# A change to a kernel

A Trainium2 kernel in raw Bass. Each change is traced through the code before it is run; then its result is given, and at the end why.

## The inputs

From the reference program:

~~~python
D_MODEL = 1024
BATCH = 1
SEQ = 512
DEPTH = 1
CHUNK = 64
Q_BLOCK = 128
ROPE_THETA = 500000.0
EPS = 1e-6
NEG = -1e30
MLA_HEADS = 8
MLA_Q_LORA = 384
MLA_KV_LORA = 256
MLA_NOPE = 64
MLA_ROPE = 32
MLA_V = 64
DSA_HEADS = 8
DSA_HEAD_DIM = 64
DSA_ROT = DSA_HEAD_DIM // 4
IDX_HEADS = 8
IDX_DIM = 64
IDX_ROT = IDX_DIM // 4
DSA_TOPK_MAX = 256
N_GROUPS = 8
EXPERTS_PER_GROUP = 4
N_EXPERTS = N_GROUPS * EXPERTS_PER_GROUP
EXPERT_FF = 256
TOPK_IN_GROUP = 2
IN_SIZES = (
    MLA_Q_LORA,
    MLA_KV_LORA,
    MLA_ROPE,
    DSA_HEADS * DSA_HEAD_DIM,
    DSA_HEADS * DSA_HEAD_DIM,
    DSA_HEADS * DSA_HEAD_DIM,
    IDX_HEADS * IDX_DIM,
    IDX_DIM,
    IDX_HEADS,
    D_MODEL,
    D_MODEL,
)
IN_WIDTH = sum(IN_SIZES)
N_META = 16
CONV_WIDTH = D_MODEL
CONV_KERNEL = 31
RWKV_HEAD = 64
RWKV_HEADS = D_MODEL // RWKV_HEAD
RWKV_WIDTH = RWKV_HEADS * RWKV_HEAD
DECAY_LORA = 64
ICLR_LORA = 64
GATE_LORA = 160
D_FF = 2816
FFN_KERNEL = 3
ALPHA = (2.0 * DEPTH) ** 0.25
def setup_inputs(seed=0):
    out = dict(first_inputs(seed))
    for name, value in second_inputs(seed + 1).items():
        if name != "x":
            out[name + "_2"] = value
    return out
def setup_inputs(seed=0):
    import zlib
    import numpy as np
    out = dict(_drawn_inputs(seed))
    spreads = {}
    factors = {'mla_q_norm_g': 2.944, 'b_router_group': 2.857, 'b_router_expert': 3.609}
    for name, (base, spread) in spreads.items():
        noise = np.random.default_rng([zlib.crc32(name.encode()), seed]).standard_normal(out[name].shape)
        drawn = base * np.exp(spread * noise) if base else spread * noise
        out[name] = __import__('jax').numpy.asarray(drawn.astype(out[name].dtype))
    for name, factor in factors.items():
        out[name] = (out[name] * factor).astype(out[name].dtype)
    return out
~~~

## The kernel

This version passes the check below. Parts that the changes do not touch are left out, as marked.

~~~python
import itertools
from contextlib import ExitStack
import numpy as np
import concourse.bass as bass
from concourse import mybir
F32 = mybir.dt.float32
F32R = mybir.dt.float32r
ALU = mybir.AluOpType
ACT = mybir.ActivationFunctionType
AX = mybir.AxisListType.X
P = 128
D = 1024
KD = D // P
T1 = 512
META = 16
# ... lines 16 to 27 left out
N_EXP, FF = 32, 256
# ... lines 29 to 31 left out
NF = D_FF // P
# ... lines 33 to 48 left out
PAIRS = N_EXP // 2
SLOTS = P // 2
# ... lines 51 to 57 stand in the diff
    ("ln_in_g", 8), ("ln_in_b", 8), ("b_gate", 16), ("conv_dw", 8 * TAPS), ("conv_dw_b", 8),
    ("conv_ln_g", 8), ("conv_ln_b", 8), ("mu", 27), ("w0", 8), ("a0", 8), ("k_k", 8), ("k_a", 8),
# ... lines 60 to 79 left out
C1, N1 = offsets(CONST1)
# ... lines 81 to 85 left out
def shape_constants():
# ... lines 87 to 98 left out
    def rotation(starts, rot):
        half = rot // 2
# ... lines 101 to 209 left out
def program(nc, x_t, slabs, moe_units, params_d, router_bias, const0, const1, const2, meta_rows, final_row, out):
    top = ExitStack()
    with top:
        count = [0]
        first_sems = []
        def sem(name, first=None):
            count[0] += 1
            if first is None:
                return top.enter_context(nc.semaphore(name))
            first_sems.append(nc.alloc_semaphore(name=name))
            return first_sems[-1]
        def sbt(ctx, name, shape, dt=F32):
            return ctx.enter_context(nc.sbuf_tensor(name, shape, dt))
# ... lines 223 to 241 left out
        def k0(name, n=P, at=0):
            return c0[:, C0[name] + at:C0[name] + at + n]
# ... lines 244 to 254 left out
        def load_slabs(sp, name=None):
# ... lines 256 to 335 left out
        class Operand:
# ... lines 337 to 346 left out
            def act(self, act, first=0, end=None):
                for k in range(first, end or self.kt):
# ... lines 349 to 351 left out
                    scaling, func, gain, bias = self.finish
# ... lines 353 to 457 left out
        def normalize(tag, src, dst, kt, t, mean, gain, bias=None, eps=EPS_RMS, func=None, sent=None, left=None, enter=None, split=None):
            centre = bias is not None
            summed, centred, squared, sq_used, rooted, scaled = norm_sems
            b_ = {id(s): norm_base[i] for i, s in enumerate(norm_sems)}
# ... lines 462 to 464 left out
            with ExitStack() as ctx:
                sq = [sbt(ctx, f"{tag}_sq{i}", [P, t]) for i in range(4)]
                std = sbt(ctx, tag + "_std", [P, t])
                rstd = left or sbt(ctx, tag + "_rstd", [P, t])
                with block() as b:
# ... lines 470 to 495 left out
                    def _(act):
# ... lines 497 to 511 left out
                        nc.scalar.activation(fold(std[:, :], t), A(1, t), ACT.Sqrt,
                                             bias=k0("eps", 1, eps)).then_inc(rooted, 1)
# ... lines 514 to 542 left out
                    if sent:
                        @b.sync
                        def _(sp):
                            done, stored, to = sent
                            for k in range(kt):
                                sp.wait_ge(done, k + 1)
                                sp.dma_start(to[:, k, :], dst(k)).then_inc(stored, 16)
# ... lines 550 to 554 left out
        class RunningNorm:
# ... lines 556 to 588 left out
            def pe_end(self, pe):
# ... lines 590 to 596 left out
                self.pe_total(1, self.sq[3], False).then_inc(running["totalled"], 1)
# ... lines 598 to 601 left out
            def dve_tile(self, dve, i, evicted):
                tt, stt = nc.vector.tensor_tensor, nc.vector.scalar_tensor_tensor
                x, t, S, Q, sq = self.x, self.t, self.S, self.Q, self.sq
# ... lines 605 to 625 left out
                if i == 4:
                    add(4)
                    self.wait(dve, "squared", 2)
                    tt(Q, sq[0], sq[1], ALU.add).then_inc(running["q_used"], 2)
                for k in {4: (2, 3), 5: (4,), 6: (5, 6)}.get(i, ()):
# ... lines 631 to 637 left out
                    tt(Q, Q, sq[k % 4], ALU.add).then_inc(running["q_used"], 1)
# ... lines 639 to 667 left out
            def act_tile(self, act, i):
                for k in range(4) if i == 3 else range(i, i + 1) if i > 3 else ():
# ... lines 670 to 672 left out
                    nc.scalar.activation(self.sq[k % 4], self.x(k), ACT.Square).then_inc(running["squared"], 1)
            def act_end(self, act):
                W, n = self.W, self.n
                self.wait(act, "var_made", 1)
                nc.scalar.activation(self.small[3][0:W, 0:n], self.small[2][0:W, 0:n], ACT.Sqrt,
                                     bias=k0("eps", 1, self.eps)[0:W, :]).then_inc(running["rooted"], 1)
        loaded, h_turned = sem("inputs_loaded"), sem("h_turned")
        gain_in = sem("ent_gain_in")
        v_back = [sem("v_back_first"), sem("v_back_rest")]
        def first_block(first, xt, meta_t):
            with ExitStack() as c1x:
                c1_at = -(-nc.sbuf_base // 32) * 32
                c1 = sbt(c1x, "c1", [P, N1])
                def k1(name, n=P, at=0):
# ... lines 687 to 690 left out
                def load(sp):
                    sp.dma_start(c0[:, :], const0).then_inc(c0_here, 16)
                    for k in range(KD):
                        sp.dma_start(xt[:, k, :], x_t[:, k, :]).then_inc(x_here[k], 16)
                    sp.dma_start(par[:, :], params_d).then_inc(loaded, 16)
                    load_slabs(sp)
                    sp.dma_start(c1[:, :], const1).then_inc(c1_here, 16)
                    sp.wait_ge(loaded, 16)
                def arrived(eng, k):
                    if k == 0:
# ... lines 701 to 706 stand in the diff
                    in_w = Weights(in_ctx, "in", side="right")
# ... lines 708 to 720 stand in the diff
            first_slabs = w.ahead("conv_in")
            came = [sem(f"ent_rows_in{t}") for t in range(4)]
# ... lines 723 to 726 left out
            with ExitStack() as ex, block() as b:
                rows = lambda n: nc.alloc_sbuf_tensor_at(n, [P, D], F32, offset=at + 4 * D * next(place))
# ... lines 729 to 731 left out
                total, minus, sq, var, ease, root = (sbt(ex, "ent_" + n, [P, 4]) for n in ("total", "minus", "sq", "var", "ease", "root"))
                dummy = sbt(ex, "ent_dummy", [P, 1])
                EPS_OF_LN, EPS_OF_RMS = 1e-5, 1e-6
                one = lambda y, t: y[:, t:t + 1]
                @b.sync
                def _(sp):
# ... lines 738 to 743 stand in the diff
                    sp.wait_ge(const2_in, 16)
                @b.gpsimd
# ... lines 746 to 748 left out
                def _(pe):
                    for t in range(4):
                        pe.wait_ge(normed, t + 1)
                        for k in range(KD):
                            mm = nc.tensor.transpose(bank(k)[:, t * P:(t + 1) * P], y[t][:, k * P:(k + 1) * P], k0("ident"))
# ... lines 754 to 756 left out
                def _(act):
# ... lines 758 to 761 left out
                    def rooted_variance(t):
                        act.wait_ge(eased, t + 1)
                        act.wait_ge(centred, t + 1)
                        nc.scalar.activation(one(root, t), one(var, t), ACT.Sqrt, scale=1.0 / D, bias=one(ease, t)).then_inc(rooted, 1)
# ... lines 766 to 768 left out
                    for t in range(4):
# ... lines 770 to 772 left out
                        nc.scalar.activation(spare[0][:, :], x[t][:, :], ACT.Square, accum_out=one(sq, t)).then_inc(squared, 1)
# ... lines 774 to 781 left out
                def _(dve):
                    v = nc.vector
                    L = lambda ins: link("dve", dve, ins)
                    def scaled(t):
                        if t == 0:
                            dve.wait_ge(gain_in, 16)
# ... lines 788 to 792 left out
                        v.tensor_scalar(one(minus, t), one(total, t), -1.0 / D, None, ALU.mult).then_inc(gained, 1)
                    def easing(t):
                        dve.wait_ge(squared, t + 1)
                        v.tensor_scalar(one(ease, t), one(sq, t), EPS_OF_LN / D, EPS_OF_LN * EPS_OF_RMS, ALU.mult, ALU.add).then_inc(eased, 1)
# ... lines 797 to 806 left out
                    for t in range(4):
                        scaled(t)
                        easing(t)
                        if t:
# ... lines 811 to 822 stand in the diff
            cc_at = here()
            cc = sbt(att, "cc", [P, 5, T1])
            kr = sbt(att, "kr", [P, T1])
            sel = [None] + [sbt(att, f"sel{i}", [P, (i + 1) * P]) for i in range(1, 4)]
            ga = h
            def rotated(dve, swapped, sined, cosed, roped, i, x, kind, prod):
# ... lines 829 to 831 left out
                nc.vector.tensor_tensor(prod[i % 2][0:rows, :], prod[i % 2][0:rows, :],
                                        k1("sin96" if kind else "sin64", T1)[0:rows, :], ALU.mult).then_inc(sined, 1)
                nc.vector.tensor_tensor(x, x, k1("cos96" if kind else "cos64", T1)[0:rows, :], ALU.mult).then_inc(cosed, 1)
# ... lines 835 to 842 left out
            with ExitStack() as px:
# ... lines 844 to 853 left out
                with block() as b:
                    sq = lambda i: gb[:, i % 4, :]
# ... lines 856 to 858 left out
                    def _(pe):
                        def late(i):
                            if i == 0:
                                pe.wait_ge(c1_here, 16)
                            if i < FIRST_ROPE:
                                pe.wait_ge(c_sq, i + 1)
                                n, mat, k, kt = (2, "mean384", i, 3) if i < 3 else (3, "mean256", i - 3, 2)
                                nc.tensor.matmul(acc[n][:, 1, :], k1(mat), sq(i), start=(k == 0), stop=(k == kt - 1)).then_inc(c_summed, 1)
# ... lines 867 to 897 left out
                    def _(act):
                        w.begin(act, ["c_q"], hx)
                        def root(j, n):
                            act.wait_ge(c_summed, n)
                            nc.scalar.activation(std(j), acc[2 + j][:, 1, :], ACT.Sqrt, bias=k0("eps", 1, EPS_RMS)).then_inc(c_root, 1)
                        def take(i):
# ... lines 904 to 907 left out
                            if i < FIRST_ROPE:
# ... lines 909 to 911 left out
                                nc.scalar.activation(sq(i), dests[i], ACT.Square).then_inc(c_sq, 1)
# ... lines 913 to 925 left out
                    def _(dve):
                        hx.dve(dve)
                        dve.wait_ge(c1_here, 16)
                        for i in range(NT - FIRST_ROPE):
                            dve.wait_ge(tile_out, FIRST_ROPE + i + 1)
                            rotated(dve, swapped, sined, cosed, roped, i, dests[FIRST_ROPE + i], FIRST_ROPE + i == KR, prod)
                            if i == 5:
# ... lines 933 to 936 left out
                                for k in range(5):
                                    gain = pcol("mla_q_norm_g", k) if k < 3 else pcol("mla_kv_norm_g", k - 3)
# ... lines 939 to 1064 left out
            w = Weights(mix, "wo", 2, side="right")
# ... lines 1066 to 1071 left out
            oy_ready, oy_out, y_sum = sem("oy_ready", True), sem("oy_out", True), sem("y_sum", True)
            xo_ready, xo_out = sem("xo_ready", True), sem("xo_out", True)
# ... lines 1074 to 1083 stand in the diff
                    def tally(k):
                        o = PCOL["router"] + 40 * k
# ... lines 1086 to 1088 left out
                        nc.tensor.matmul(acc[1][64:128, 1, :], k0("mean1024", 64), sq[k % 4][:, :], start=(k == 0),
# ... lines 1090 to 1106 left out
                def _(act):
# ... lines 1108 to 1122 left out
                    nc.scalar.activation(mstat[:, 3:4], mstat[:, 2:3], ACT.Sqrt, scale=1.0 / D,
                                         bias=k0("eps", 1, EPS_LN)[0:META, :]).then_inc(m_rooted, 1)
                    def take(i):
                        act.wait_ge(xo_out, i + 1)
                        nc.scalar.activation(h[:, i, :], xt[:, i, :], ACT.Copy, scale=pcol("norm_ffn_g", i)).then_inc(gained, 1)
                        if i >= 4:
                            act.wait_ge(tallied, i - 3)
                        nc.scalar.activation(sq[i % 4][:, :], xt[:, i, :], ACT.Square).then_inc(squared, 1)
                    tile_loop(act, w, [("w_out", KD, 8)], take)
                @b.vector
                def _(dve):
# ... lines 1134 to 1138 left out
                    nc.vector.tensor_scalar(mstat[:, 1:2], mstat[:, 0:1], -1.0 / D, None, ALU.mult).then_inc(m_centred, 1)
# ... lines 1140 to 1172 left out
                    w.all_pool(pool, ["w_o_a", "w_o_b", "w_out"])
                @b.sync
# ... lines 1175 to 1180 stand in the diff
            pairs = [(kind, qt, i) for kind in kinds for qt in range(4) for i in range(HEADS // 2)]
            NP = len(pairs)
            two = range(2)
            with ExitStack() as ax, block() as b:
# ... lines 1185 to 1192 left out
                to = lambda p, half: half[:, pairs[p][2], pairs[p][1] * P:(pairs[p][1] + 1) * P]
# ... lines 1194 to 1232 left out
                def _(dve):
# ... lines 1234 to 1246 left out
                    def low(p):
                        o = pairs[p][0][4]
                        dve.wait_ge(o_hi, p + 1)
                        nc.vector.tensor_tensor(to(p, o.lo), obank(p), to(p, o.hi).bitcast(F32), ALU.subtract).then_inc(o_lo, 1)
# ... lines 1251 to 1261 left out
                def _(act):
# ... lines 1263 to 1273 left out
                    def high(p):
                        act.wait_ge(o_ready, p + 1)
                        nc.scalar.activation(to(p, pairs[p][0][4].hi), obank(p), ACT.Copy).then_inc(o_hi, 1)
# ... lines 1277 to 1291 left out
        def route(xt, x1, h, k1, h_tok, comb, rank, passes, first_units, make_onehot, list_slots, indices, fetch):
# ... lines 1293 to 1295 left out
            x_turned, x_parted = sem("rt_x_turned", True), sem("rt_x_parted", True)
            with ExitStack() as rx, block() as b:
                rb = sbt(rx, "rt_bias", [P, 40])
                lg = sbt(rx, "rt_lg", [P, 4, 40])
                df, e1 = sbt(rx, "rt_df", [P, 4, 8]), sbt(rx, "rt_e1", [P, 4, 8])
                g8, hot = sbt(rx, "rt_g8", [P, 4, 8]), sbt(rx, "rt_hot8", [P, 4, 8])
                t32, a32, b32 = (sbt(rx, f"rt_{n}32", [P, 4, 32]) for n in "tab")
                small = sbt(rx, "rt_small", [P, 10, 4])
                cnt, limits = sbt(rx, "rt_cnt", [P, 2]), sbt(rx, "rt_limits", [P, 2, 7])
# ... lines 1305 to 1310 stand in the diff
                by_token = acc[2][:, 1, 0:384].rearrange("p (t n) -> p t n", t=4)
                def bc(i, n):
                    return small[:, i, :].unsqueeze(2).to_broadcast([P, 4, n])
# ... lines 1314 to 1324 stand in the diff
                    nc.gpsimd.memset(lgt[:, :], 0.0).then_inc(cleared, 1)
                    nc.gpsimd.memset(chosen[:, 4, :], 0.0).then_inc(cleared, 1)
# ... lines 1327 to 1332 left out
                def _(pe):
                    pe.wait_ge(lgt_made, 2)
                    for tok in range(4):
                        mm = nc.tensor.transpose(by_token[:, tok, :], lgt[:, tok * P:(tok + 1) * P], k0("ident")[0:96, 0:96])
                    mm.then_inc(lg_turned, 1)
                    for i in range(8):
                        if i >= 4:
                            pe.wait_ge(parted, i - 3)
                        tok, half = i // 2, i % 2
# ... lines 1342 to 1345 left out
                    def x_rows(i):
# ... lines 1347 to 1350 left out
                        tok, half = i // 2, i % 2
# ... lines 1352 to 1354 left out
                        mm.then_inc(x_turned, 1)
# ... lines 1356 to 1359 left out
                    nc.tensor.matmul(places[:, 0:5 * N_EXP], k1("before"), chosen[:, :, :].rearrange("p t n -> p (t n)"), start=True, stop=False)
                    for t in range(4):
                        mm = nc.tensor.matmul(places[:, N_EXP * (t + 1):5 * N_EXP].rearrange("p (a n) -> p a n", a=4 - t), k1("ones"),
                                              chosen[:, t, :].unsqueeze(1).to_broadcast([P, 4 - t, N_EXP]), start=False, stop=(t == 3))
# ... lines 1364 to 1371 stand in the diff
                    L = lambda ins: link("dve", dve, ins)
                    dve.wait_ge(cleared, 1)
# ... lines 1374 to 1420 left out
                    L(v.tensor_tensor(comb[:, :, :, 0:2], of_pair(a32), of_pair(b32), ALU.add))
                    dve.wait_ge(ranked, 1)
                    L(v.scalar_tensor_tensor(out=rank[:, :, :], in0=acc[3][:, 1, 0:4 * N_EXP].rearrange("p (t n) -> p t n", t=4),
                                             scalar=AWAY, in1=chosen[:, 0:4, :], op0=ALU.add, op1=ALU.mult))
# ... lines 1425 to 1431 stand in the diff
                    indices(dve, 0, 0, first=True)
                    make_onehot(dve, 0, 2)
                    indices(dve, 0, 1, first=True)
                @b.scalar
                def _(act):
                    act.wait_ge(cleared, 1)
                    nc.scalar.activation(lgt[0:40, :], acc[0][0:40, 1, :], ACT.Copy).then_inc(lgt_made, 1)
                    nc.scalar.activation(dummy[:, 0:1], k0("eps", 1, EPS_RMS), ACT.Sqrt)
                    act.wait_ge(lg_turned, 1)
                    nc.scalar.activation(rstd[:, :], by_token[:, :, 64], ACT.Sqrt, bias=k0("eps", 1, EPS_RMS)).then_inc(rooted, 1)
# ... lines 1442 to 1447 left out
                    def x_rows(i):
                        act.wait_ge(x_turned, i + 1)
                        nc.scalar.activation(x1[:, i // 2, i % 2 * 512:i % 2 * 512 + 512], acc[i % 4][:, 0, :], ACT.Copy).then_inc(x_parted, 1)
                    act.wait_ge(shifted, 1)
                    nc.scalar.activation(e1[:, :, :], df[:, :, :], ACT.Exp).then_inc(exped, 1)
                    act.wait_ge(paired, 1)
# ... lines 1454 to 1466 stand in the diff
            whole = lambda i: h[:, 2 * i:2 * i + 2, :].rearrange("p a t -> p (a t)")
            rows, xts = [whole(0), whole(1)], [whole(2), whole(3)]
            number = {key: u for u, key in enumerate(MOE_UNITS)}
            LOADS = 16 * MOE_N // MOE_RING
            USED = MOE_N // 2
            used = [sem("moe_first_used", True), sem("moe_second_used", True)]
            onehot, listed, index_made, taken = sem("onehot_made", True), sem("slots_listed", True), sem("index_made", True), sem("list_taken", True)
            unused_found, x_turned = sem("unused_found", True), sem("rows_turned", True)
# ... lines 1475 to 1477 left out
            silued, hid_made, hid_turned, hidt_made = sem("silued", True), sem("hid_made", True), sem("hid_turned", True), sem("hidt_made", True)
            put_back, y_free, stepped, moved_on = sem("rows_back", True), sem("y_free", True), sem("pool_stepped", True), sem("moved_on", True)
            bank = lambda i: acc[i // 2][:, i % 2, :]
            GU, Y, XT, HT = (0, 1), (2, 3), (4, 5), 6
            the_list = bank(7)[:, 256:261]
            SIDE = (slice(0, SLOTS), slice(SLOTS, P))
            by_row = lambda ap: bass.IndirectOffsetOnAxis(ap=ap[:, 0:1], axis=0)
# ... lines 1485 to 1504 stand in the diff
                v = nc.vector
                dve.wait_ge(listed, at + n + 1)
                v.tensor_scalar(unused[:, :], the_list[:, 4:5], 0.0, k1("unused", 1), ALU.is_equal, ALU.mult).then_inc(unused_found, 1)
                if first:
                    ins = v.tensor_scalar(index[n % 2][:, :], the_list[:, 4:5], -1.0, 0.0, ALU.add, ALU.max)
                dve.wait_ge(unused_found, at + n + 1)
                if not first:
                    ins = v.scalar_tensor_tensor(out=index[n % 2][:, :], in0=the_list[:, 4:5], scalar=-1.0, in1=unused[:, :],
# ... lines 1513 to 1519 left out
            def fetch(pool, at, n, first=False):
                pool.wait_ge(index_made, at + n + 1)
                if n >= 2:
                    pool.wait_ge(x_turned, at * 2 + 2 * n - 2)
# ... lines 1524 to 1529 left out
            with ExitStack() as tx:
                route(xt, x1, h, k1, sbt(tx, "h_tok", [P, 4, D]), comb, rank, passes, first_units,
                      make_onehot, list_slots, indices, fetch)
# ... lines 1533 to 1539 stand in the diff
                        body(ps * PAIRS)
                def consumed(eng, at, key):
                    for side in range(2):
                        u = number[key + (side,)]
# ... lines 1544 to 1550 stand in the diff
                        for j in range(MOE_RING):
                            sp.wait_ge(used[j % 2], turn * (MOE_RING // 2) + j // 2 + 1)
                            sp.dma_start(ringm[j][:, :], moe_units[bass.ds(chunk * MOE_RING + j, 1)]
                                         .rearrange("a p n -> (a p) n")).then_inc(unit_here[j], 16)
                @b.tensor
                def _(pe):
                    mmul = nc.tensor.matmul
                    def turn_rows(at, n):
                        pe.wait_ge(fetched[n % 2], at * 8 + 16 * (n // 2) + 16)
                        for k in range(KD):
                            mm = nc.tensor.transpose(bank(XT[k // 4])[:, k % 4 * P:k % 4 * P + P], rows[n % 2][:, k * P:(k + 1) * P],
                                                     k0("ident"))
                            if k % 4 == 3:
                                mm.then_inc(x_turned, 1)
                    def body(at):
                        def unit(key):
                            u = number[key]
                            pe.wait_ge(unit_here[u % MOE_RING], at * (LOADS // PAIRS) + 16 * (u // MOE_RING + 1))
                            return ringm[u % MOE_RING], used[u % 2]
                        def gate_up(n):
                            for made in xt_half:
                                pe.wait_ge(made, at + n + 1)
                            if n >= 2:
                                pe.wait_ge(hid_made, at + n - 1)
                            for i in range(2):
                                pair = [unit((n, "gate_up", i, side)) for side in range(2)]
                                for q in range(4):
                                    k = 4 * i + q
                                    for side, (w, done) in enumerate(pair):
                                        mm = mmul(bank(GU[n % 2])[SIDE[side], :], xts[n % 2][:, k * P + SLOTS * side:k * P + SLOTS * side + SLOTS],
                                                  w[:, q * 512:q * 512 + 512], start=(k == 0), stop=(k == KD - 1))
                                        if q == 3:
                                            mm.then_inc(done, 1)
# ... lines 1584 to 1590 stand in the diff
                            if n:
                                for out_ in y_half:
                                    pe.wait_ge(out_, at + n)
                            pair = [unit((n, "down", 0, side)) for side in range(2)]
# ... lines 1595 to 1601 stand in the diff
                        gate_up(0)
                        list_slots(pe, at, 2)
                        turn_rows(at, 1)
                        for n in range(PAIRS):
                            if n + 1 < PAIRS:
                                gate_up(n + 1)
                            turn_hidden(n)
                            if n + 3 < PAIRS + 2:
                                list_slots(pe, at, n + 3)
# ... lines 1611 to 1613 left out
                        for out_ in y_half:
                            pe.wait_ge(out_, at + PAIRS)
# ... lines 1616 to 1618 left out
                def _(act):
                    cp_ = lambda d, s_: nc.scalar.activation(d, s_, ACT.Copy)
                    nc.scalar.activation(idle[:, :], k0("eps", 1, 3), ACT.Silu)
                    def slots(at, n):
                        act.wait_ge(x_turned, at * 2 + 2 * n + 1)
                        cp_(xts[n % 2][:, 0:512], bank(XT[0])).then_inc(xt_half[0], 1)
# ... lines 1625 to 1633 stand in the diff
                                act.wait_ge(y_free, at + n)
                            cp_(ys[:, 0:512], bank(Y[0])).then_inc(y_half[0], 1)
                        silu(0)
                        slots(at, 1)
                        for n in range(PAIRS):
                            if n + 1 < PAIRS:
                                silu(n + 1)
                            if n + 2 < PAIRS + 1:
                                slots(at, n + 2)
                            rows_out(n)
                        act.wait_ge(y_free, at + PAIRS)
# ... lines 1645 to 1647 left out
                def _(dve):
                    v = nc.vector
                    def slots(at, n):
                        dve.wait_ge(x_turned, at * 2 + 2 * n + 2)
                        v.tensor_copy(xts[n % 2][:, 512:1024], bank(XT[1])).then_inc(xt_half[1], 1)
                    def body(at):
# ... lines 1654 to 1666 stand in the diff
                                dve.wait_ge(y_free, at + n)
                            v.tensor_copy(ys[:, 512:1024], bank(Y[1])).then_inc(y_half[1], 1)
                        def next_ranks():
                            dve.wait_ge(onehot, at + PAIRS)
                            v.tensor_scalar(rank[:, :, :], rank[:, :, :], -float(SLOTS), None, ALU.add).then_inc(moved_on, PAIRS)
                            dve.wait_ge(moved_on, at + PAIRS)
# ... lines 1673 to 1689 left out
                        dve.wait_ge(y_free, at + PAIRS)
# ... lines 1691 to 1693 left out
                def _(pool):
                    def body(at):
# ... lines 1696 to 1709 left out
                        pool.wait_ge(fetched[1], at * 8 + 8 * PAIRS + 16)
# ... lines 1711 to 1717 left out
        def mixers(rx, pool_of_h, h, k2, wa, enter):
            xg = sbt(rx, "xg", [P, 2, T2])
            kk_r, r = pool_of_h[:, :, :, :].rearrange("p s k t -> p s (k t)"), pool_of_h[:, 1, :, :]
            here = lambda: -(-nc.sbuf_base // 32) * 32
# ... lines 1722 to 1747 left out
        def convolution_and_keys(cx, w, cp, cv, cv_at, v_at, a_at, wa, xg, h, r, k, v, a, wc, k2, last_y):
# ... lines 1749 to 1769 left out
            ksq_made, ksq_used, rooted, bounded, inverted, owned = (sem("kk_" + n) for n in ("sq", "summed", "root", "bounded", "inverted", "owned"))
# ... lines 1771 to 1781 left out
            with ExitStack() as nx, block() as b:
# ... lines 1783 to 1796 left out
                ksq, sq = lambda i: kk[:, i, :], lambda q: kk[:, q % 4, :]
# ... lines 1798 to 1805 left out
                def _(pe):
# ... lines 1807 to 1814 left out
                    def behind_gate(i):
                        if i == GATE:
                            pe.wait_ge(conv_done, 8)
                            pe.wait_ge(s_made, 1)
                            over(LN, k0("mean1024"), total).then_inc(summed, 1)
# ... lines 1820 to 1822 left out
                        elif i == GATE + 3:
                            pe.wait_ge(centred, 8)
                            pe.wait_ge(q_made, 1)
                            over(LN, k0("mean1024"), total_sq).then_inc(sq_summed, 1)
# ... lines 1827 to 1850 left out
                def _(act):
# ... lines 1852 to 1876 left out
                    def squares(first, end):
                        for q in range(first, end):
# ... lines 1879 to 1882 left out
                            nc.scalar.activation(sq(q), cv[:, q, :], ACT.Square).then_inc(squared, 1)
# ... lines 1884 to 1955 left out
                def _(dve):
# ... lines 1957 to 1988 left out
                    def mix(i):
# ... lines 1990 to 2091 left out
                    nc.gpsimd.tensor_copy(own[:, :, :], k0("ident")[0:16, 0:16].unsqueeze(2).to_broadcast([16, 16, 64])).then_inc(owned, 1)
# ... lines 2093 to 2130 left out
        def recurrence(r, k, v, kk, a, o, wc, k2, kk_r, last_y):
# ... lines 2132 to 2235 left out
            with ExitStack() as nx, block() as b:
                unit = lambda name: [sbt(nx, f"{name}{u}", [P, 8, CH]) for u in two]
                both = lambda name: sbt(nx, name, [P, 16, CH])
                of = lambda x, u: x[:, 8 * u:8 * u + 8, :]
# ... lines 2240 to 2251 left out
                S = [sbt(nx, f"S{i}", [P, 8, 64]) for i in range(3)]
# ... lines 2253 to 2270 left out
                def _(pe):
                    mmul = nc.tensor.matmul
# ... lines 2273 to 2297 left out
                    def level_x(ti, u, l):
# ... lines 2299 to 2306 left out
                        for q, c, c0_, cn in items(ti):
                            here, there = part(c, cn), part(1 - c, cn)
# ... lines 2309 to 2396 left out
                                mm = nc.tensor.transpose(rows, x, k0("ident"))
# ... lines 2398 to 2503 left out
                def rows_of(eng_copy, ti, w, g, from_bank):
# ... lines 2505 to 2508 left out
                    for c, (c0_, cn) in enumerate(tiles[ti][2]):
                        rows = part(c, cn)
                        if w == TM_V:
                            to = uv[c]
                        elif w == TM_K:
                            to = ak(ti, c)
                        elif c == 0:
                            to = ak(ti, 1)
                        elif stays(ti + 1):
                            to = ak(ti + 1, 0)
# ... lines 2519 to 2583 left out
                def _(dve):
# ... lines 2585 to 2600 left out
                    half, joined = some.rearrange("p (i j) -> p i j", j=8), flat(prods).rearrange("p (i j k) -> p i j k", i=8, j=8)
# ... lines 2602 to 2780 left out
        def group_norm_and_gate(xt, r, k, v, o, xg, k2, h, w):
# ... lines 2782 to 2785 left out
            with ExitStack() as nx, block() as b:
                sq = [xt[:, 2 * i:2 * i + 2, :].rearrange("p a t -> p (a t)")[:, 0:T3] for i in range(4)]
# ... lines 2788 to 2878 left out
                    nc.gpsimd.tensor_copy(own[:, :, :], k0("ident")[0:16, 0:16].unsqueeze(2).to_broadcast([16, 16, 64])).then_inc(owned, 1)
# ... lines 2880 to 2972 left out
        def ffn(h, free_at, spare_at, ln1, w, w_at):
            up_ready, up_read, tapped, silued, hid_made = (sem("ff_" + n) for n in ("up_ready", "up_read", "tapped", "silued", "hid"))
            dn_ready, dn_out, stored = sem("ff_dn_ready"), sem("ff_dn_out"), sem("out_stored")
            with ExitStack() as fx:
# ... lines 2977 to 2979 left out
                hid = sbt(fx, "ff_hid", [P, NF, T3])
                ht = lambda q: h[:, q, O3:]
                wd = Weights(fx, "fd", 2, free_at)
                EARLY = 8
                spare = [free_at + 2 * 4096 + 4 * T1 * i for i in range(4)] + spare_at + [
                    low_at + 4 * T1 * i for i in range((w_at - low_at) // (4 * T1))]
                early = [(f"fd_x{n}{f}", f + (n == "lo") * EARLY) for n in ("hi", "lo") for f in range(EARLY)]
                early = [nc.alloc_sbuf_tensor_at(name, [P, T1], F32R, offset=spare[i]) if i < len(spare) else sbt(fx, name, [P, T1], F32R)
# ... lines 2988 to 2990 left out
                with ExitStack() as ux, block() as b:
# ... lines 2992 to 3016 left out
                    def _(act):
                        hx.act(act)
                        act.wait_ge(padded, 4)
                        def silu(f):
# ... lines 3021 to 3119 left out
        with ExitStack() as second:
            with ExitStack() as first:
                meta_t = first.enter_context(nc.sbuf_tensor("meta_t", [P, KD, META], F32, side="right"))
                xt = first.enter_context(nc.sbuf_tensor("xt", [P, KD, T1], F32, side="right"))
                x1, gain = first_block(first, xt, meta_t)
# ... lines 3125 to 3148 left out
~~~

## The check

Each version is built for the chip and then run in the instruction-level simulator with its race detector on. The run must end, and the outputs must be finite and agree with the reference within bounds. A version can fail by a data race, a semaphore race, a deadlock, NaN or inf, wrong values, a read of memory that it has not written, or a refusal by the build. The simulator fills memory that was never written with NaN and refuses most reads of bytes that still belong to an earlier tile.

## Change 1, to the kernel above

~~~diff
--- before.py
+++ after.py
@@ -51,7 +51,8 @@
 MOE_STEPS = [("gate_up", 0)] + [step for n in range(PAIRS) for step in (("gate_up", n + 1), ("down", n)) if step[1] < PAIRS]
 MOE_UNITS = [(n, kind, i, side) for kind, n in MOE_STEPS for i in range(2 if kind == "gate_up" else 1) for side in range(2)]
 MOE_N = len(MOE_UNITS)
-MOE_RING = 12
+MOE_RING = 16
+MOE_EARLY, MOE_HIGH = 3, 12
 UNIT = 2 * D
 PARAM_COLS = [
     ("norm_mix_g", 8), ("mla_q_norm_g", 3), ("mla_kv_norm_g", 2), ("norm_ffn_g", 8), ("final_norm_g", 8),
@@ -701,6 +702,7 @@
                         eng.wait_ge(c0_here, 16)
                     eng.wait_ge(x_here[k], 16)
                 c1_here = sem("c1_here", True)
+                unit_here = [sem(f"moe_in{j}", True) for j in range(MOE_RING)]
                 with ExitStack() as mix:
                     mix_rstd = sbt(mix, "mix_rstd", [P, T1])
                     in_ctx = ExitStack()
@@ -708,13 +710,12 @@
                     normalize("mix", lambda k: xt[:, k, :], lambda k: h[:, k, :], KD, T1, k0("mean1024"),
                               None, left=mix_rstd, enter=(load, arrived), split=(in_w, "c_q"))
                     with ExitStack() as att:
-                        attention_part(att, mix, xt, h, k1, mix_rstd, meta_t, c1_here, in_ctx, in_w, c1_at + 4 * C1["cos64"])
+                        attention_part(att, mix, xt, h, k1, mix_rstd, meta_t, c1_here, in_ctx, in_w, c1_at + 4 * C1["cos64"],
+                                       unit_here)
                 x1 = first.enter_context(nc.sbuf_tensor("x1_tok", [P, 4, D], F32, side="right"))
                 gain = xt[:, 0:2, :].rearrange("p a t -> p (a t)")
-                def for_seam(sp):
-                    sp.dma_start(gain, final_row.to_broadcast([P, D])).then_inc(gain_in, 16)
                 with ExitStack() as mx:
-                    experts(mx, xt, x1, h, k1, for_seam)
+                    experts(mx, xt, x1, h, k1, unit_here)
             return x1, gain
         def enter_second(x1, gain, meta_t, h, c2, turned, w, at):
             const2_in = sem("const2_in")
@@ -738,6 +739,8 @@
                     for t in range(4):
                         sp.dma_start(x[t][:, :], moe_d[t * P:(t + 1) * P, :]).then_inc(came[t], 16)
                         sp.dma_start(y[t][:, :], moe_d[T1 + t * P:T1 + (t + 1) * P, :]).then_inc(came[t], 16)
+                        if t == 0:
+                            sp.dma_start(gain, final_row.to_broadcast([P, D])).then_inc(gain_in, 16)
                     sp.dma_start(c2[:, :], const2).then_inc(const2_in, 16)
                     for t in range(4):
                         sp.wait_ge(came[t], 32)
@@ -811,12 +814,13 @@
                             inverted(t - 1)
                     dve.wait_ge(normed, 3)
                     inverted(3)
-        def attention_part(att, mix, xt, h, k1, mix_rstd, meta_t, c1_here, in_ctx, w, tables_at):
+        def attention_part(att, mix, xt, h, k1, mix_rstd, meta_t, c1_here, in_ctx, w, tables_at, unit_here):
             here = lambda: -(-nc.sbuf_base // 32) * 32
             qk_at = here()
             qb, kb = sbt(att, "qb", [P, 4, T1]), sbt(att, "kb", [P, 4, T1])
             qi_at = here()
             qi, ki = sbt(att, "qi", [P, 4, T1]), sbt(att, "ki", [P, T1])
+            vb_at = here()
             vb = sbt(att, "vb", [P, 4, 512])
             wi = sbt(att, "wi", [P, 4, HEADS])
             gb = sbt(att, "gb", [P, KD, T1])
@@ -1074,10 +1078,13 @@
             gained, squared, tallied = sem("xo_gained", True), sem("xo_squared", True), sem("xo_tallied", True)
             with ExitStack() as px, block() as b:
                 yx = Operand(px, "yo", KD, T1, hi=nc.alloc_sbuf_tensor_at("yo_xhi", [P, KD, T1], F32R, offset=qk_at))
-                sq = [sbt(px, f"xo_sq{i}", [P, T1]) for i in range(4)]
+                sq = [nc.alloc_sbuf_tensor_at(f"xo_sq{i}", [P, T1], F32, offset=vb_at + 4 * T1 * i) for i in range(4)]
                 mrow, mspare, mstat = (sbt(px, "xo_meta_" + n, [META, c]) for n, c in (("rows", D), ("squares", D), ("stats", 4)))
                 m_in, m_centred, m_squared, m_rooted, m_normed, m_turned, m_scaled = (sem("meta_" + n, True) for n in (
                     "in", "centred", "squared", "rooted", "normed", "turned", "scaled"))
+                earliest = [nc.alloc_sbuf_tensor_at(f"moe_early{u}", [P, UNIT], F32, offset=nc.sbuf_top - 4 * UNIT * (u + 1))
+                            for u in range(MOE_EARLY)]
+                assert nc.sbuf_base <= nc.sbuf_top - 4 * UNIT * MOE_EARLY
                 yx.start(lambda k: h[:, k, :])
                 @b.tensor
                 def _(pe):
@@ -1175,6 +1182,8 @@
                 def _(sp):
                     sp.dma_start(mrow[:, :], meta_rows).then_inc(m_in, 16)
                     load_slabs(sp, "w_out")
+                    for u, early in enumerate(earliest):
+                        sp.dma_start(early[:, :], moe_units[u]).then_inc(unit_here[u], 16)
         attend_sems = [sem("att_" + n, True) for n in ("s_ready", "s_out", "probs", "scaled", "pt_ready", "pt_out", "o_ready", "o_hi", "o_lo")]
         def attend(kinds, w):
             s_ready, s_out, probs, scaled, pt_ready, pt_out, o_ready, o_hi, o_lo = attend_sems
@@ -1305,6 +1314,7 @@
                 chosen = sbt(rx, "rt_chosen", [P, 5, N_EXP])
                 c32 = sbt(rx, "rt_c32", [P, 4, N_EXP])
                 lgt = sbt(rx, "rt_lgt", [96, T1])
+                second_onehot = sbt(rx, "rt_onehot", [P, 4, 2, SLOTS])
                 rstd, dummy = sbt(rx, "rt_rstd", [P, 4]), sbt(rx, "rt_dummy", [P, 2])
                 cleared, lgt_made, lg_turned = sem("rt_cleared", True), sem("rt_lgt_made", True), sem("rt_lg_turned", True)
                 rooted, inverted = sem("rt_rooted", True), sem("rt_inverted", True)
@@ -1314,11 +1324,13 @@
                 @b.sync
                 def _(sp):
                     sp.dma_start(rb[:, :], router_bias.to_broadcast([P, 40])).then_inc(biased, 16)
-                    first_units(sp, 0, 4)
+                    first_units(sp, MOE_EARLY, 6)
                     for t in range(4):
                         sp.wait_ge(parted, 2 * t + 2)
                         sp.dma_start(tok_d[t * P:(t + 1) * P, :], h_tok[:, t, :]).then_inc(kept, 16)
-                    first_units(sp, 4, MOE_RING)
+                    first_units(sp, 6, MOE_HIGH)
+                    sp.wait_ge(x_turned, 8)
+                    first_units(sp, MOE_HIGH, MOE_HIGH + 2)
                     sp.wait_ge(kept, 64)
                 @b.gpsimd
                 def _(pool):
@@ -1364,8 +1376,8 @@
                     mm.then_inc(ranked, 1)
                     for i in range(4, 8):
                         x_rows(i)
-                    for n in range(2):
-                        list_slots(pe, 0, n)
+                    list_slots(pe, 0, 0)
+                    list_slots(pe, 0, 1, second_onehot)
                 @b.vector
                 def _(dve):
                     v = nc.vector
@@ -1425,7 +1437,7 @@
                     L(v.tensor_scalar(rank[:, :, :], rank[:, :, :], -AWAY, None, ALU.add))
                     L(v.tensor_reduce(cnt[:, 0:1], acc[3][:, 1, 4 * N_EXP:5 * N_EXP], AX, ALU.max))
                     make_onehot(dve, 0, 0)
-                    make_onehot(dve, 0, 1)
+                    make_onehot(dve, 0, 1, second_onehot)
                     L(v.tensor_tensor(limits[:, 1, :], cnt[:, 0:1].to_broadcast([P, 7]), limits[:, 0, :], ALU.is_gt))
                     L(v.tensor_reduce(cnt[:, 1:2], limits[:, 1, :], AX, ALU.add))
                     L(v.tensor_scalar(passes[:, :], cnt[:, 1:2], 1.0, None, ALU.add))
@@ -1454,13 +1466,13 @@
                     nc.scalar.activation(small[:, 5, :], small[:, 3, :], ACT.Exp).then_inc(exped2, 1)
                     for i in range(8):
                         x_rows(i)
-        def experts(mx, xt, x1, h, k1, for_seam):
+        def experts(mx, xt, x1, h, k1, unit_here):
             comb, rank = sbt(mx, "comb", [P, 4, PAIRS, 5]), sbt(mx, "rank", [P, 4, N_EXP])
             I32 = mybir.dt.int32
             passes = mx.enter_context(nc.sbuf_tensor("passes", [P, 1], I32))
-            ringm = [mx.enter_context(nc.sbuf_tensor(f"moe_ring{j}", [P, UNIT], F32, side="right")) for j in range(MOE_RING)]
-            unit_here = [sem(f"moe_in{j}", True) for j in range(MOE_RING)]
-            gm = [sbt(mx, f"onehot{i}", [P, 4, 2, SLOTS]) for i in range(2)]
+            ringm = [mx.enter_context(nc.sbuf_tensor(f"moe_ring{j}", [P, UNIT], F32, side="right")) for j in range(MOE_HIGH)]
+            ringm += [xt[:, i:i + 4, :].rearrange("p a t -> p (a t)") for i in (0, 4)]
+            gm = sbt(mx, "onehot", [P, 4, 2, SLOTS])
             index = [mx.enter_context(nc.sbuf_tensor(f"index{i}", [P, 1], I32)) for i in range(2)]
             index_y = [mx.enter_context(nc.sbuf_tensor(f"index_y{i}", [P, 1], I32)) for i in range(8)]
             unused, cs = sbt(mx, "unused_slot", [P, 1]), sbt(mx, "comb_slots", [P, 4])
@@ -1485,20 +1497,20 @@
             def first_units(sp, lo, hi):
                 for u in range(lo, hi):
                     sp.dma_start(ringm[u][:, :], moe_units[u]).then_inc(unit_here[u], 16)
-            def make_onehot(dve, at, n):
+            def make_onehot(dve, at, n, to=gm):
                 if n >= 2:
-                    dve.wait_ge(listed, at + n - 1)
+                    dve.wait_ge(listed, at + (n if n >= 3 else 1))
                 pair = 2 * (n % PAIRS)
-                nc.vector.tensor_tensor(gm[n % 2][:, :, :, :],
+                nc.vector.tensor_tensor(to[:, :, :, :],
                                         k1("iota", SLOTS).unsqueeze(1).unsqueeze(1).to_broadcast([P, 4, 2, SLOTS]),
                                         rank[:, :, pair:pair + 2].unsqueeze(3).to_broadcast([P, 4, 2, SLOTS]),
                                         ALU.is_equal).then_inc(onehot, 1)
-            def list_slots(pe, at, n):
+            def list_slots(pe, at, n, of=gm):
                 pe.wait_ge(onehot, at + n + 1)
                 if n:
                     pe.wait_ge(taken, at + n)
                 for t in range(4):
-                    mm = nc.tensor.matmul(the_list, gm[n % 2][:, t, :, :].rearrange("p s n -> p (s n)"), comb[:, t, n % PAIRS, :],
+                    mm = nc.tensor.matmul(the_list, of[:, t, :, :].rearrange("p s n -> p (s n)"), comb[:, t, n % PAIRS, :],
                                           start=(t == 0), stop=(t == 3))
                 mm.then_inc(listed, 1)
             def indices(dve, at, n, first=False):
@@ -1533,7 +1545,8 @@
             with ExitStack() as ex, block() as b:
                 ys = sbt(ex, "y_rows", [P, D])
                 idle = sbt(ex, "silu_idle", [P, 1])
-                sl, hid, hidt = [[sbt(ex, f"{n}{i}", [P, FF]) for i in range(2)] for n in ("silu", "hid", "hid_t")]
+                sl, hid, hidt = (sbt(ex, n, [P, FF]) for n in ("silu", "hid", "hid_t"))
+                ringm.extend(sbt(ex, f"moe_ring{j}", [P, UNIT]) for j in range(MOE_HIGH + 2, MOE_RING))
                 def each_pass(eng, body):
                     count = eng.value_load(passes[0:1, 0:1], min_val=1, max_val=T1 // SLOTS)
                     with eng.Fori(0, count) as ps:
@@ -1544,7 +1557,7 @@
                         eng.wait_ge(used[u % 2], at * (USED // PAIRS) + u // 2 + 1)
                 @b.sync
                 def _(sp):
-                    for_seam(sp)
+                    first_units(sp, MOE_HIGH + 2, MOE_RING)
                     count = sp.value_load(passes[0:1, 0:1], min_val=1, max_val=T1 // SLOTS)
                     with sp.Fori(0, count * (MOE_N // MOE_RING) - 1) as turn:
                         chunk = (turn + 1) % (MOE_N // MOE_RING)
@@ -1584,7 +1597,7 @@
                         def turn_hidden(n):
                             pe.wait_ge(hid_made, at + n + 1)
                             for f in range(2):
-                                mm = nc.tensor.transpose(bank(HT)[:, f * P:(f + 1) * P], hid[n % 2][:, f * P:(f + 1) * P], k0("ident"))
+                                mm = nc.tensor.transpose(bank(HT)[:, f * P:(f + 1) * P], hid[:, f * P:(f + 1) * P], k0("ident"))
                             mm.then_inc(hid_turned, 1)
                         def down(n):
                             pe.wait_ge(hidt_made, at + n + 1)
@@ -1595,7 +1608,7 @@
                             for f in range(2):
                                 for half in range(2):
                                     for side, (w, done) in enumerate(pair):
-                                        mm = mmul(bank(Y[half])[SIDE[side], :], hidt[n % 2][:, f * P + SLOTS * side:f * P + SLOTS * side + SLOTS],
+                                        mm = mmul(bank(Y[half])[SIDE[side], :], hidt[:, f * P + SLOTS * side:f * P + SLOTS * side + SLOTS],
                                                   w[:, f * D + half * 512:f * D + half * 512 + 512], start=(f == 0), stop=(f == 1))
                                         if f == 1 and half == 1:
                                             mm.then_inc(done, 1)
@@ -1625,9 +1638,9 @@
                     def body(at):
                         def silu(n):
                             consumed(act, at, (n, "gate_up", 1))
-                            if n >= 2:
-                                act.wait_ge(hid_made, at + n - 1)
-                            nc.scalar.activation(sl[n % 2][:, :], bank(GU[n % 2])[:, 0:FF], ACT.Silu).then_inc(silued, 1)
+                            if n:
+                                act.wait_ge(hid_made, at + n)
+                            nc.scalar.activation(sl[:, :], bank(GU[n % 2])[:, 0:FF], ACT.Silu).then_inc(silued, 1)
                         def rows_out(n):
                             consumed(act, at, (n, "down", 0))
                             if n:
@@ -1654,13 +1667,13 @@
                         def hidden(n):
                             dve.wait_ge(silued, at + n + 1)
                             dve.wait_ge(taken, at + n + 1)
-                            if n >= 2:
-                                dve.wait_ge(hid_turned, at + n - 1)
-                            v.scalar_tensor_tensor(out=hid[n % 2][:, :], in0=sl[n % 2][:, :], scalar=cs[:, n % 4:n % 4 + 1],
+                            if n:
+                                dve.wait_ge(hid_turned, at + n)
+                            v.scalar_tensor_tensor(out=hid[:, :], in0=sl[:, :], scalar=cs[:, n % 4:n % 4 + 1],
                                                    in1=bank(GU[n % 2])[:, FF:2 * FF], op0=ALU.mult, op1=ALU.mult).then_inc(hid_made, 1)
                         def turned(n):
                             dve.wait_ge(hid_turned, at + n + 1)
-                            v.tensor_copy(hidt[n % 2][:, :], bank(HT)[:, 0:FF]).then_inc(hidt_made, 1)
+                            v.tensor_copy(hidt[:, :], bank(HT)[:, 0:FF]).then_inc(hidt_made, 1)
                         def rows_out(n):
                             consumed(dve, at, (n, "down", 0))
                             if n:
~~~

### Trace

1. Hunks in order.
- Constants: `MOE_RING` 12 to 16; `MOE_EARLY`=3 and `MOE_HIGH`=12 are new.
- `unit_here` is made earlier, with 16 semaphores, and passed into `attention_part` and `experts`.
- `for_seam` is dropped; the `gain` load moves to `enter_second` after the t=0 row loads.
- `vb_at` is recorded; `xo_sq0..3` now lie on `vb`; three `moe_early` tiles lie below `nc.sbuf_top`, loaded after `w_out`.
- Router: `second_onehot`; unit loads split into 3..5, 6..11, 12..13.
- Experts: 12 right-side slots, two slots on `xt`, two in `ex`; `gm` becomes single; `make_onehot` and `list_slots` take a buffer.
- `sl`, `hid`, `hidt` become single, with tighter waits.

2. Do the ring counts fit 16? Units: 16 pairs × (4 gate_up + 2 down) = 96. LOADS = 16·96/16 = 96, per pair 6, so pass 1 (`at`=16) adds 96 to each slot's wait, which is six loads of 16. The first load of a slot needs 16; u=95 needs 16·(5+1)=96. The loader makes `count*6-1` turns plus the initial 16 units, so count·96 units in all. At turn 0, j=0 waits `used[0]` >= 1 and j=15 waits `used[1]` >= 8. Unit 15 is the eighth odd unit. Middle turn 2, j=6: 16+3+1=20 even units, ending with unit 38, which sits in slot 6. Every load is consumed, so none is left over. Counts agree.

3. Who loads each first unit? 0..2 come from `earliest`, 3..5 from `first_units(sp, MOE_EARLY, 6)`, 6..11 next, 12..13 after `sp.wait_ge(x_turned, 8)`, 14..15 in the experts' sync stream. Each once, each on its own semaphore. `ringm.extend` runs before 14 and 15 are used, and the route call stops at 13.

4. Is `xt` free for slots 12 and 13? In `route`, `x_rows(i)` transposes into `acc[i % 4][:, 0, :]` and increments `x_turned`; eight increments come from the one PE stream, whose matmuls complete in program order by the Trainium skill's TensorE page. The wait at 8 therefore stands behind the transposes that move the rows to `x1`. The wait depends on no unit load, so it cannot close a cycle. The views are [P, 4, 512] flattened to [P, 2048], F32, exactly UNIT. Other readers of `xt` in left-out router lines cannot be checked.

5. Does `gain` now race with slot 12, since it lies on `xt[:, 0:2, :]`? The load is issued in `enter_second`, a later block than the experts' one; every unit in slot 12 has been waited for by PE before its matmul, and the experts' block has ended. The reader does `dve.wait_ge(gain_in, 16)` at t=0, and no wait stands before the load in its sync stream. The old load inside the experts would have collided; it is gone. Ordered.

6. `xo_sq` on `vb`: four tiles of 2048 bytes fill 8192, which is [P, 4, 512] F32. `vb` feeds attention, whose blocks are earlier. ACT rewrites `sq[i % 4]` only after `tallied` >= i-3. `yo_xhi` on `qk_at` spans 16 KiB, qb plus kb, and `vb` lies after `ki`. No overlap is printed.

7. Do the early tiles land where `ringm[0..2]` will be? They lie at sbuf_top − 8192·(u+1), and successive right-side ring tiles step down by 8192 as well. The starting tops differ: in the `xo` block `Weights(mix, "wo", 2, side="right")` is still on the right; later that is gone and `x1_tok` (4·1024·4 = 16384 bytes) stands there. The addresses agree if the wo weights take 16384 bytes. Two buffers, each a high and a low slab of 8·128·4 = 4096 bytes, give 16384, which matches. The `Weights` class is left out; the ffn's `free_at + 2 * 4096` names only 8192 at one place, which could be one of the two parts. Not settled by print, and there is no assert on equality.

8. Does anything overwrite the early tiles meanwhile? The assert `nc.sbuf_base <= nc.sbuf_top - 4 * UNIT * MOE_EARLY` comes after all px tiles. Later the area is ring slots, with no other tenant if step 7 holds. The loads may outlive the block, but PE waits on `unit_here[u]` at 16.

9. Single `gm`. Route: onehot 0 into `gm`, 1 into `second_onehot`, 2 into `gm` after `listed` >= 1, when list 0 has been read. List 1 reads `second_onehot`, as `list_slots(pe, 0, 1, second_onehot)`. In the body n=3 waits `listed` >= at+3, meaning lists 0..2 are done; n=10 waits at+10; n=18 (next pass's 2) waits at+18, lists 0..17, the last of which PE issues at trip 14 as `list_slots(pe, at, 17)`. Data is safe.

10. Could that tighter wait deadlock? PE issues list n+2 in trip n-1 after `turn_hidden(n-1)`, and list 2 after `gate_up(0)`. If DVE makes onehot n+3 in trip n, list n+2 needs `hidden(n-1)`, onehot n+2 and indices n+1, all earlier on DVE. Only a make of 3 ahead of `slots(at, 0)` would close a cycle with `gate_up(0)`. The DVE order is in left-out lines.

11. Single `sl`, `hid`, `hidt`. `silu(1)` waits `hid_made` >= at+1, so `hidden(0)` has read `sl`. `hidden(1)` waits `hid_turned` >= at+1, so the transposes of 0 have read `hid`. `turned(1)` writes `hidt` after `hid_turned` >= at+2, which PE raises after `down(0)` in its stream; matmuls finish in order, so `hidt` is free. Last trip n=15 is the same. Across passes, `silu(0)` waits for the new gate_up(0), which follows `turn_hidden(15)` on PE, itself behind `hid_made`.
Cycle check: `silu(n+1)` needs `hidden(n)`, which needs `silu(n)` and `turn_hidden(n-1)`; PE reaches that after `gate_up(n)`, which needs `hid_made` only to n-1. No cycle.

12. Space: `ex` holds 4096+4+3·1024+2·8192 = 23556 bytes. The route context holds `h_tok` 16384 plus printed rx tiles: rb 160, lg 640, four of 128, three of 512, small 160, chosen 640, c32 512, lgt 2048, onehot 2048 and small ones, over 24 KiB. Its 2 KiB growth equals what `gm` lost, so the old peak holds and `ex` fits under it. Slot 14 and the start of slot 15 overlay `h_tok`, whose stores were awaited by `sp.wait_ge(kept, 64)`; the rest of slot 15 lies on router tiles, whose block has ended.

13. Weighing: no printed line fails. The riskiest new access is PE reading `ringm[0]` filled under `moe_early0`; the address match rests on 16384 bytes of wo weights equalling `x1_tok`, and the ordering on `pe.wait_ge(unit_here[...])`. A mismatch would give wrong values; next would be a deadlock at onehot 3. The forecast is a pass.

Verdict before the run: it passes the check (chance of passing: 70 in 100).

### Result

The version read memory that it had not written, or went out of bounds.

~~~text
RuntimeError: Attempt to read data for sbuf tensor moe_ring0 (id: 87) accessed memory that's potentially conflicting with
  - moe_early0_3991 (line 1085, 
~~~

## Trying a fix

The message, cut after "line 1085,", refuses a read through `moe_ring0` because its bytes conflict with `moe_early0`. `sp.dma_start(early[:, :], moe_units[u])` fills units 0 to 2 through the `moe_early` tensors. `experts` then allocates new tensors over those bytes, and `first_units(sp, MOE_EARLY, 6)` starts at 3, so nothing has been written through `moe_ring0` when `gate_up(0)` reads `w[...]` from `ringm[0]`. The wait on `unit_here[0]` orders the load but does not change the owner of the bytes. The new `earliest` tensors and the later start set this off; units 1 and 2 have the same slip. A repair must read and refill these slots through the tensors that received the first units, while keeping their right-side space reserved. Reloading in `experts` would undo the early load.

~~~diff
--- before.py
+++ after.py
@@ -704,4 +704,5 @@
                 c1_here = sem("c1_here", True)
                 unit_here = [sem(f"moe_in{j}", True) for j in range(MOE_RING)]
+                earliest = []
                 with ExitStack() as mix:
                     mix_rstd = sbt(mix, "mix_rstd", [P, T1])
@@ -712,9 +713,9 @@
                     with ExitStack() as att:
                         attention_part(att, mix, xt, h, k1, mix_rstd, meta_t, c1_here, in_ctx, in_w, c1_at + 4 * C1["cos64"],
-                                       unit_here)
+                                       unit_here, earliest)
                 x1 = first.enter_context(nc.sbuf_tensor("x1_tok", [P, 4, D], F32, side="right"))
                 gain = xt[:, 0:2, :].rearrange("p a t -> p (a t)")
                 with ExitStack() as mx:
-                    experts(mx, xt, x1, h, k1, unit_here)
+                    experts(mx, xt, x1, h, k1, unit_here, earliest)
             return x1, gain
         def enter_second(x1, gain, meta_t, h, c2, turned, w, at):
@@ -815,5 +816,5 @@
                     dve.wait_ge(normed, 3)
                     inverted(3)
-        def attention_part(att, mix, xt, h, k1, mix_rstd, meta_t, c1_here, in_ctx, w, tables_at, unit_here):
+        def attention_part(att, mix, xt, h, k1, mix_rstd, meta_t, c1_here, in_ctx, w, tables_at, unit_here, earliest):
             here = lambda: -(-nc.sbuf_base // 32) * 32
             qk_at = here()
@@ -1083,5 +1084,5 @@
                 m_in, m_centred, m_squared, m_rooted, m_normed, m_turned, m_scaled = (sem("meta_" + n, True) for n in (
                     "in", "centred", "squared", "rooted", "normed", "turned", "scaled"))
-                earliest = [nc.alloc_sbuf_tensor_at(f"moe_early{u}", [P, UNIT], F32, offset=nc.sbuf_top - 4 * UNIT * (u + 1))
+                earliest += [nc.alloc_sbuf_tensor_at(f"moe_early{u}", [P, UNIT], F32, offset=nc.sbuf_top - 4 * UNIT * (u + 1))
                             for u in range(MOE_EARLY)]
                 assert nc.sbuf_base <= nc.sbuf_top - 4 * UNIT * MOE_EARLY
@@ -1467,9 +1468,10 @@
                     for i in range(8):
                         x_rows(i)
-        def experts(mx, xt, x1, h, k1, unit_here):
+        def experts(mx, xt, x1, h, k1, unit_here, earliest):
             comb, rank = sbt(mx, "comb", [P, 4, PAIRS, 5]), sbt(mx, "rank", [P, 4, N_EXP])
             I32 = mybir.dt.int32
             passes = mx.enter_context(nc.sbuf_tensor("passes", [P, 1], I32))
             ringm = [mx.enter_context(nc.sbuf_tensor(f"moe_ring{j}", [P, UNIT], F32, side="right")) for j in range(MOE_HIGH)]
+            ringm[:MOE_EARLY] = earliest
             ringm += [xt[:, i:i + 4, :].rearrange("p a t -> p (a t)") for i in (0, 4)]
             gm = sbt(mx, "onehot", [P, 4, 2, SLOTS])
~~~

Slots 0 to 2 are now loaded, read and refilled through the `moe_early` tensors, so the refused read disappears. The three right-side allocations remain as reservations and are never written, so space totals and semaphore counts stay unchanged. The risk left is the address: likely the `wo` weights take 16384 bytes, like `x1_tok`; otherwise the early tiles overlap a neighbour. A deadlock in the left-out Vector order around onehot 3 could also have been hidden. A pass is the likelier outcome. Chance of passing: 80 in 100.

The patched version passed the check.

The run confirms that the check accepts slots 0 to 2 once the tensors that receive the first units are also the ones read. It proves no address, and it did not run on a chip. If the early tiles and the reservations coincide, as is likely, the program moves the same bytes in the same order as before and only the check is quieted. Nothing of the change is given up. The `wo` size is a guess at left-out lines.

## Why change 1 failed

The rule that decides the case is the check's own: it refuses most reads of bytes that still belong to an earlier tile. Equal addresses and a finished load do not satisfy it; for most reads, this matmul's among them, the tensor that is read must be the one that was written. Before the change the rule was kept, because `first_units(sp, 0, 4)` and `first_units(sp, 4, MOE_RING)` filled all slots through `ringm`.

If the two places coincide, which the passing run supports without printing addresses, a chip would read the landed data, since the Trainium skill's DMA page says that the full 16 means that all data has landed.

The trace in hindsight. Step 7 went wrong. It asked only whether the early tiles "land where `ringm[0..2]` will be" and took equal addresses as enough, although the check's text states the rule on bytes of an earlier tile.

Step 3 counted a load for every slot but treated 0..2 as loaded without asking through which tensor. Step 8 closed on `unit_here` reaching 16, which orders the transfer only. Step 13 even named PE reading `ringm[0]` "filled under `moe_early0`" and called it the riskiest access, yet it expected wrong values from a mismatch and a pass otherwise; equal addresses are refused too.

The possible deadlock in steps 10 and 13 did not occur in the patched version, which leaves the lines of `make_onehot` and `list_slots` as the change wrote them.

To carry over. When a change loads data through one tensor and later code reads the same bytes through another allocation, check that the bytes are read through the tensor that was written, or a view of it, not only that address and semaphore agree.
